# A change to a kernel

A Trainium2 kernel in Tile for eight cores. Each change is traced through the code before it is run; then its result is given, and at the end why.

## The inputs

From the reference program:

~~~python
D_MODEL = 1024
BATCH = 1
SEQ = 1024
DEPTH = 2
N_A = DEPTH // 2
N_B = DEPTH - N_A
LRU_WIDTH = D_MODEL
LRU_HEADS = 8
LRU_BLOCK = LRU_WIDTH // LRU_HEADS
LRU_CONV = 4
LRU_C = 8.0
N_HEADS = 8
HEAD_DIM = D_MODEL // N_HEADS
Q_BLOCK = 128
D_FF = 3 * D_MODEL
FFN_CONV = 3
DN_ALPHA = (2 * DEPTH) ** 0.25
DN_BETA = (8 * DEPTH) ** -0.25
LN_EPS = 1e-5
kernel_name = "yoco_rglru_stickbreak_convffn_deepnorm"
_drawn_inputs = setup_float32
def setup_float32(seed: int = 0) -> dict:
    key = jax.random.key(0)
    ks = jax.random.split(key, 24)
    f32 = jnp.float32
    def nrm(k, shape, fan_in, gain=1.0):
        return jax.random.normal(k, shape, f32) * (gain * fan_in ** -0.5)
    def small(k, shape):
        return 0.01 * jax.random.normal(k, shape, f32)
    W, HD = LRU_WIDTH, N_HEADS * HEAD_DIM
    u = jax.random.uniform(ks[8], (N_A, W), f32, minval=0.9, maxval=0.999)
    s = u ** (1.0 / LRU_C)
    lru_a_param = jnp.log(s) - jnp.log1p(-s)
    kv_w = jnp.concatenate([nrm(ks[11], (D_MODEL, HD), D_MODEL),
                            nrm(ks[12], (D_MODEL, HD), D_MODEL, DN_BETA)], axis=1)
    return {
        "x": jax.random.normal(ks[0], (BATCH, SEQ, D_MODEL), f32),
        "lru_w_in": nrm(ks[1], (N_A, D_MODEL, 2 * W), D_MODEL),
        "lru_b_in": small(ks[2], (N_A, 2 * W)),
        "lru_conv_w": nrm(ks[3], (N_A, LRU_CONV, W), LRU_CONV),
        "lru_conv_b": small(ks[4], (N_A, W)),
        "lru_w_gates": nrm(ks[5], (N_A, LRU_HEADS, LRU_BLOCK, 2 * LRU_BLOCK), LRU_BLOCK),
        "lru_b_gates": small(ks[6], (N_A, LRU_HEADS, 2 * LRU_BLOCK)),
        "lru_a_param": lru_a_param,
        "lru_w_out": nrm(ks[9], (N_A, W, D_MODEL), W, DN_BETA),
        "lru_b_out": small(ks[10], (N_A, D_MODEL)),
        "kv_w": kv_w,
        "attn_w_q": nrm(ks[13], (N_B, D_MODEL, HD), D_MODEL),
        "attn_w_out": nrm(ks[14], (N_B, HD, D_MODEL), HD, DN_BETA),
        "ffn_w_up": nrm(ks[15], (DEPTH, D_MODEL, 2 * D_FF), D_MODEL),
        "ffn_conv_w": nrm(ks[16], (DEPTH, FFN_CONV, 2 * D_FF), FFN_CONV),
        "ffn_conv_b": small(ks[17], (DEPTH, 2 * D_FF)),
        "ffn_w_down": nrm(ks[18], (DEPTH, D_FF, D_MODEL), D_FF, DN_BETA),
        "ln_g": 1.0 + small(ks[19], (DEPTH, 2, D_MODEL)),
        "ln_b": small(ks[20], (DEPTH, 2, D_MODEL)),
    }
def setup_float32(seed=0):
    import zlib
    import numpy as np
    out = dict(_drawn_inputs(seed))
    spreads = {}
    factors = {'lru_b_in': 4.072,
     'lru_conv_b': 4.596,
     'lru_b_gates': 62.106,
     'lru_b_out': 7.919,
     'ffn_conv_b': 8.0,
     'ln_g': 2.688,
     'ln_b': 2.768}
    for name, (base, spread) in spreads.items():
        noise = np.random.default_rng([zlib.crc32(name.encode()), seed]).standard_normal(out[name].shape)
        drawn = base * np.exp(spread * noise) if base else spread * noise
        out[name] = __import__('jax').numpy.asarray(drawn.astype(out[name].dtype))
    for name, factor in factors.items():
        out[name] = (out[name] * factor).astype(out[name].dtype)
    return out
def setup_inputs():
    return {k: jnp.asarray(v).astype(jnp.bfloat16) for k, v in setup_float32(0).items()}
~~~

## The kernel

This version passes the check below.

~~~python
from concourse import mybir
import concourse.bass as bass
from concourse.masks import make_identity
A = mybir.ActivationFunctionType
O = mybir.AluOpType
BF = mybir.dt.bfloat16
F32 = mybir.dt.float32
I32 = mybir.dt.int32
E = mybir.EngineType
GROUPS = [list(range(8))]
ALPHA = 4 ** 0.25
EPS = 1e-5
NH = 2
HT = 512
WT = 3
ON = 64
SCALE = 128 ** -0.5
def input_shard_spec():
    c = ("core_a", "core_b", "hbm")
    return {
        "lru_conv_w": (None, None, c),
        "lru_conv_b": (None, c),
        "lru_w_gates": (None, c, None, None),
        "lru_b_gates": (None, c, None),
        "lru_a_param": (None, c),
        "attn_w_q": (None, None, c),
    }
def kernel(tc, ins, outs):
    nc = tc.nc
    out = outs[0][0]
    x = ins["x"][0]
    V, S, T, P, SY = nc.vector, nc.scalar, nc.tensor, nc.gpsimd, nc.sync
    import contextlib
    with contextlib.ExitStack() as es:
        cp = es.enter_context(tc.sbuf_pool(name="const", bufs=1))
        wp = es.enter_context(tc.sbuf_pool(name="wts", bufs=1))
        ap = es.enter_context(tc.sbuf_pool(name="act", bufs=1))
        tp = es.enter_context(tc.sbuf_pool(name="tmp", bufs=2))
        ps = es.enter_context(tc.psum_pool(name="ps", bufs=1))
        pid = SY.partition_id()
        def psum(tag, bufs, shape, dt=F32):
            return ps.tile(shape, dt, name=tag, tag=tag, bufs=bufs)
        def mmt():
            return psum("mm", 4, [128, 512])
        def tps():
            return psum("tp", 2, [128, 8, 128], BF)
        es.enter_context(tc.manual_schedule(engines={E.PE, E.Activation, E.DVE, E.Pool}))
        def keep_warm(n):
            if n:
                pw = mmt()
                for _ in range(n):
                    T.matmul(pw[:], lhsT=ident[:], rhs=ident[:].unsqueeze(1).to_broadcast([128, 4, 128]), start=True, stop=True)
        ident = cp.tile([128, 128], BF, name="ident")
        make_identity(nc, ident[:])
        w_up, w_dn = [None, None], [None, None]
        def new_dn(l):
            w_dn[l] = [wp.tile([128, 8, 1024], BF, name=f"w_dn{l}{j}", tag=f"w_dn{j}") for j in range(3)]
        new_dn(0)
        xr = []
        def load_x(b):
            t = w_dn[0][1][:, b]
            SY.dma_start(out=t, in_=x[b * 128:(b + 1) * 128, :])
            xr.append(t)
        stgA = cp.tile([10, 128], BF, name="stgA")
        stgB = cp.tile([72, 128], BF, name="stgB")
        stg2 = cp.tile([8, 2, 384], BF, name="stg2")
        S.dma_start(out=stgA[2:6, :], in_=ins["lru_conv_w"][0])
        S.dma_start(out=stgA[6:7, :], in_=ins["lru_conv_b"][:, :])
        S.dma_start(out=stgA[7:9, :], in_=ins["lru_b_gates"][0, 0].rearrange("(h n) -> h n", h=2))
        S.dma_start(out=stgA[9:10, :], in_=ins["lru_a_param"][:, :])
        for b in range(4):
            load_x(b)
        SY.dma_start(out=stgA[0:2, :], in_=ins["lru_b_in"][0].rearrange("(h n) -> h n", h=2)[:, bass.ds(pid * 128, 128)])
        w_in = wp.tile([128, 8, 2, 128], BF, name="w_in", tag="w_in")
        win_v = ins["lru_w_in"][0].rearrange("(a p) (h n) -> p a h n", p=128, h=2)
        for a, b, h in ((0, 4, 1), (4, 8, 1), (0, 8, 0)):
            SY.dma_start(out=w_in[:, a:b, h, :], in_=win_v[:, a:b, h, bass.ds(pid * 128, 128)])
        wg = wp.tile([128, 256], BF, name="wg")
        P.dma_start(out=wg[:], in_=ins["lru_w_gates"][0, 0])
        P.dma_start(out=stgB[0:8, :], in_=ins["lru_b_out"][0].rearrange("(a n) -> a n", a=8))
        P.dma_start(out=stgB[8:40, :], in_=ins["ln_g"].rearrange("l i (a n) -> (l i a) n", a=8))
        P.dma_start(out=stgB[40:72, :], in_=ins["ln_b"].rearrange("l i (a n) -> (l i a) n", a=8))
        for b in range(4, 8):
            load_x(b)
        xo_r = ap.tile([128, 1024], BF, name="xo_r", tag="xr", bufs=4)
        for h in range(NH):
            SY.dma_start(out=xo_r[h * 64:(h + 1) * 64, :], in_=x[bass.ds(pid * 64 + h * 512, 64), :])
        SY.dma_start(out=stg2[0:6], in_=ins["ffn_conv_w"].rearrange("l k (h n) -> (l k) h n", h=2)[:, :, bass.ds(pid * 384, 384)])
        SY.dma_start(out=stg2[6:8], in_=ins["ffn_conv_b"].rearrange("l (h n) -> l h n", h=2)[:, :, bass.ds(pid * 384, 384)])
        flight = []
        DEP = mybir.DependencyInfo(mybir.DependencyClass.Sync, mybir.DependencyReason.DATA)
        def wload(dst, src, depth=3, after=None):
            d = SY.dma_start(out=dst, in_=src)
            if after is not None:
                tc.add_manual_dep(d.ins, after.ins.name, DEP, reason="load pacing")
            if len(flight) >= depth:
                tc.add_manual_dep(d.ins, flight[-depth].ins.name, DEP, reason="load pacing")
            flight.append(d)
        def load_k(dst, src, step, depth=3, aa=None, after=None):
            for a in aa or range(0, dst.shape[1], step):
                wload(dst[:, a:a + step], src[:, a:a + step], depth, after)
        w_out = wp.tile([128, 8, 1024], BF, name="w_out", tag="w_1k")
        load_k(w_out, ins["lru_w_out"][0].rearrange("(a p) n -> p a n", p=128), 1)
        def load_up(l, n=8, after=None):
            t = wp.tile([128, 8, 2, 384], BF, name=f"w_up{l}", tag="w_up")
            v = ins["ffn_w_up"][l].rearrange("(a p) (h n) -> p a h n", p=128, h=2)
            w_up[l] = t
            def piece(i, after=None):
                a, h = i // 2 * 2, i % 2
                wload(t[:, a:a + 2, h, :], v[:, a:a + 2, h, bass.ds(pid * 384, 384)], after=after)
            for i in range(n):
                piece(i)
            return piece
        def load_dn(l, j, **kw):
            load_k(w_dn[l][j], ins["ffn_w_down"][l].rearrange("(r j p) n -> j p r n", j=3, p=128)[j], 1, 3 + l, **kw)
        up_piece = load_up(0, 1)
        xT = [w_dn[0][2][:, h * 4:h * 4 + 4, :].rearrange("p a (b n) -> p (a b) n", b=2) for h in range(NH)]
        ones = cp.tile([128, 128], BF, name="ones")
        P.memset(ones[:], 1.0 / 1024)
        maskneg = cp.tile([128, 128], BF, name="maskneg")
        P.memset(maskneg[:], 0.0)
        P.affine_select(out=maskneg[:], in_=maskneg[:], pattern=[[-1, 128]], compare_op=O.is_gt,
                        fill=-1e30, base=0, channel_multiplier=1)
        zeros = cp.tile([128, 1], F32, name="zeros")
        tab = cp.tile([128, 1], F32, name="tab")
        P.memset(zeros[:], 0.0)
        xb = tp.tile([128, 3 + 1024], BF, name="xb", tag="pb")
        P.memset(xb[:, 0:3], 0.0)
        comm = {}
        def open_comm(bufs, n):
            cm = tc.collective(replica_groups=GROUPS, shared_outs=[b[:] for b in bufs], sems=n)
            comm["cm"], comm["cc"], comm["i"] = cm, cm.__enter__(), 0
        def close_comm():
            comm["cm"].__exit__(None, None, None)
        def exchange(dst, src, **kw):
            cc = comm["cc"]
            sem = cc.sems[comm["i"]]
            comm["i"] += 1
            n = cc.remote_dma_broadcast_einops(dst, src, remote_sem=sem, **kw)
            cc.wait_inc(sem, n, acquire=[dst])
        def table(func):
            S.activation(out=tab[:], in_=zeros[:], func=func)
        def transpose_x(b, eng):
            pt = [tps(), psum("mm", 4, [128, 8, 128], BF)] if eng is S else [tps()] * 2
            for a in range(8):
                T.transpose(pt[a // 4][:, a], xr[b][:, a * 128:(a + 1) * 128], ident[:])
            dst = xT[b // 4][:, :, (b % 4) * 128:(b % 4) * 128 + 128]
            V.tensor_copy(out=dst[:, 0:4], in_=pt[0][:, 0:4])
            (S.copy if eng is S else eng.tensor_copy)(out=dst[:, 4:8], in_=pt[1][:, 4:8])
        parA = cp.tile([128, 10], F32, name="parA")
        parB = cp.tile([128, 72], F32, name="parB")
        par2 = cp.tile([128, 6, 8], F32, name="par2")
        B_Y, B_X, CW, CB, BGI, BGR, APM = 0, 1, 2, 6, 7, 8, 9
        LG, LB = 8, 40
        def col(i, n=1):
            return parA[:, i:i + n]
        der = cp.tile([128, 8], F32, name="der")
        dg = tp.tile([128, 4, 128], BF, name="dg", tag="ge")
        def params_a():
            pt = tps()
            T.transpose(pt[:, 0, 0:10], stgA[:], ident[0:10, 0:10])
            V.tensor_copy(out=parA[:], in_=pt[:, 0, 0:10])
        def params_der():
            S.activation(out=der[:, 2:3], in_=col(APM), func=A.Softplus, scale=-1.0)
            V.tensor_scalar(out=der[:, 3:5], in0=parA[:, BGI:BGI + 2], scalar1=0.5, scalar2=None, op0=O.mult)
            for k in range(4):
                V.tensor_scalar(out=dg[:, k], in0=ident[:], scalar1=col(CW + k), scalar2=None, op0=O.mult)
            V.tensor_scalar(out=der[:, 1:2], in0=der[:, 2:3], scalar1=-4.0, scalar2=None, op0=O.mult)
        def params_b():
            pt = tps()
            T.transpose(pt[:, 0, 0:72], stgB[:], ident[0:72, 0:72])
            V.tensor_copy(out=parB[:], in_=pt[:, 0, 0:72])
            V.tensor_scalar(out=parB[:, LG:LG + 32], in0=parB[:, LG:LG + 32], scalar1=0.375, scalar2=None, op0=O.mult)
            pt = tps()
            for i in range(6):
                T.transpose(pt[:, 0, i * 8:i * 8 + 8], stg2[:, i // 3, (i % 3) * 128:(i % 3) * 128 + 128], ident[0:8, 0:8])
            V.tensor_copy(out=par2[:].rearrange("p a b -> p (a b)"), in_=pt[:, 0, 0:48])
        hs = tp.tile([128, 1024], F32, name="hs", tag="m_a", bufs=3)
        lru_src = [ap.tile([128, 8, ON], BF, name=f"lru_src{h}", tag=f"f_src{h}0") for h in range(NH)]
        L = [{}, {}]
        def lru_p(h, hh, ks=range(8)):
            if ks[0] == 0:
                L[h]["yx"[hh]] = mmt()
            p = L[h]["yx"[hh]]
            for k in ks:
                T.matmul(p[:], lhsT=w_in[:, k, hh], rhs=xT[h][:, k], start=(k == 0), stop=(k == 7))
        def lru_xb(h):
            S.activation(out=xb[:, 3 + h * HT:3 + (h + 1) * HT], in_=L[h]["x"][:], func=A.Identity, bias=col(B_X))
        def lru_conv(h):
            p = mmt()
            for k in range(4):
                T.matmul(p[:], lhsT=dg[:, k], rhs=xb[:, h * HT + k:h * HT + k + HT], start=(k == 0), stop=(k == 3))
            xc = tp.tile([128, HT], BF, name="xc", tag="ob", bufs=4)
            S.activation(out=xc[:], in_=p[:], func=A.Identity, bias=col(CB))
            L[h]["xc"] = xc
        def lru_gates(h):
            gr, gi = mmt(), mmt()
            T.matmul(gr[:], lhsT=wg[:, 128:256], rhs=L[h]["xc"][:], start=True, stop=True)
            T.matmul(gi[:], lhsT=wg[:, 0:128], rhs=L[h]["xc"][:], start=True, stop=True)
            L[h]["gr"], L[h]["gi"] = gr, gi
        def lru_tanh(h, g, b):
            t = tp.tile([128, HT], F32, name=f"t{g}", tag="acc", bufs=5)
            S.activation(out=t[:], in_=L[h]["g" + g][:], func=A.Tanh, bias=der[:, b:b + 1], scale=0.5)
            L[h]["t" + g] = t
        def lru_a(h):
            av = tp.tile([128, HT], F32, name="av", tag="acc", bufs=5)
            S.activation(out=av[:], in_=L[h]["tr"][:], func=A.Exp, bias=der[:, 1:2], scale=der[:, 1:2])
            L[h]["av"] = av
        def lru_a2(h):
            tr, av = (L[h][n] for n in ("tr", "av"))
            V.scalar_tensor_tensor(out=tr[:], in0=av[:], scalar=-1.0, in1=av[:], op0=O.mult, op1=O.mult)
            V.tensor_scalar(out=tr[:], in0=tr[:], scalar1=1.0, scalar2=0.0, op0=O.add, op1=O.max)
            L[h]["a2"] = tr
        def lru_gx(h):
            gx = tp.tile([128, HT], F32, name="gx", tag="wt", bufs=WT)
            V.scalar_tensor_tensor(out=gx[:], in0=L[h]["ti"][:], scalar=1.0, in1=L[h]["xc"][:], op0=O.add, op1=O.mult)
            L[h]["gx"] = gx
        def lru_sqrt(h):
            a2 = L[h]["a2"]
            S.activation(out=a2[:], in_=a2[:], func=A.Sqrt, scale=0.25)
            if h == 0:
                V.memset(a2[:, 0:1], 0.5)
        def lru_gelu(h):
            yg = tp.tile([128, HT], BF, name="yg", tag="ob", bufs=4)
            S.activation(out=yg[:], in_=L[h]["y"][:], func=A.Gelu_apprx_tanh, bias=col(B_Y))
            L[h]["yg"] = yg
        def lru_scan(h):
            a2, gx, yg = L[h]["a2"], L[h]["gx"], L[h]["yg"]
            V.tensor_tensor(out=gx[:], in0=gx[:], in1=a2[:], op=O.mult)
            hv = hs[:, h * HT:(h + 1) * HT]
            V.tensor_tensor_scan(out=hv, data0=L[h]["av"][:], data1=gx[:],
                                 initial=(0.0 if h == 0 else hs[:, HT - 1:HT]), op0=O.mult, op1=O.add)
            L[h]["last"] = V.tensor_tensor(out=lru_src[h][:].rearrange("p a b -> p (a b)"), in0=hv, in1=yg[:], op=O.mult)
            exchange(lru_dst[h][:], lru_src[h][:], rearrange="R p S f -> S p R f")
        MAGIC = 0x5F3759DF
        bias_t = {}
        def bias_tile(idx):
            if idx not in bias_t:
                bias_t[idx] = tp.tile([128, 8, ON], BF, name=f"lnb{idx}", tag="lnb")
                P.tensor_copy(out=bias_t[idx][:], in_=parB[:, LB + idx * 8:LB + idx * 8 + 8].unsqueeze(2).to_broadcast([128, 8, ON]))
            return bias_t[idx]
        class Norm:
            def __init__(self, pm, res, idx, nm):
                self.pm, self.res, self.idx, self.nm = pm, res, idx, nm
            def sums(self):
                self.yb = tp.tile([128, 8, ON], BF, name="yb")
                self.sq = tp.tile([128, 8, ON], BF, name="sq")
                yb, sq = self.yb, self.sq
                for g in range(2):
                    r = slice(g * 4, g * 4 + 4)
                    V.scalar_tensor_tensor(out=yb[:, r], in0=self.res[:, r], scalar=ALPHA, in1=self.pm[:, r], op0=O.mult, op1=O.add)
                    if g == 0:
                        S.activation(out=sq[:, 0:4], in_=yb[:, 0:4], func=A.Square)
                V.tensor_tensor(out=sq[:, 4:8], in0=yb[:, 4:8], in1=yb[:, 4:8], op=O.mult)
            def stats(self, tag="tp"):
                self.s1 = mmt() if tag == "mm" else psum("tp", 2, [128, 512])
                self.s2 = psum("tp", 2, [128, 512])
                for s, t in ((self.s1, self.yb), (self.s2, self.sq)):
                    for a in range(8):
                        T.matmul(s[:, 0:ON], lhsT=ones[:], rhs=t[:, a], start=(a == 0), stop=(a == 7))
                self.m2 = tp.tile([128, ON], F32, name="m2")
                S.activation(out=self.m2[:], in_=self.s1[:, 0:ON], func=A.Square)
            def root(self, mid=None):
                s1, s2, yb, idx = self.s1[:, 0:ON], self.s2[:, 0:ON], self.yb, self.idx
                m2 = self.m2
                xc = tp.tile([128, 8, ON], F32, name="xcen")
                def centre(a):
                    r = slice(2 * a, 2 * a + 2)
                    V.tensor_tensor(out=xc[:, r], in0=yb[:, r], in1=s1.unsqueeze(1).to_broadcast([128, 2, ON]), op=O.subtract)
                    for i in (2 * a, 2 * a + 1):
                        g = parB[:, LG + idx * 8 + i:LG + idx * 8 + i + 1]
                        if i % 2 == 0 or i == 3:
                            S.activation(out=xc[:, i], in_=xc[:, i], func=A.Copy, scale=g)
                        else:
                            P.tensor_scalar(out=xc[:, i], in0=xc[:, i], scalar1=g, scalar2=None, op0=O.mult)
                vv = tp.tile([128, ON], F32, name="vv")
                r0 = tp.tile([128, ON], I32, name="r0")
                rs = r0[:].bitcast(F32)
                t = tp.tile([128, ON], F32, name="t")
                centre(0)
                V.scalar_tensor_tensor(out=vv[:], in0=s2, scalar=EPS, in1=m2[:], op0=O.add, op1=O.subtract)
                centre(1)
                V.tensor_scalar(out=vv[:], in0=vv[:], scalar1=EPS, scalar2=None, op0=O.max)
                centre(2)
                V.tensor_scalar(out=r0[:], in0=vv[:].bitcast(I32), scalar1=-0.5, scalar2=float(MAGIC), op0=O.mult, op1=O.add)
                if mid:
                    mid()
                centre(3)
                V.tensor_tensor(out=t[:], in0=rs, in1=rs, op=O.mult)
                V.tensor_tensor(out=t[:], in0=t[:], in1=vv[:], op=O.mult)
                V.scalar_tensor_tensor(out=t[:], in0=t[:], scalar=-10.0 / 3, in1=t[:], op0=O.add, op1=O.mult)
                V.scalar_tensor_tensor(out=t[:], in0=t[:], scalar=5.0, in1=rs, op0=O.add, op1=O.mult)
                self.xc, self.t = xc, t
            def mul(self, sl):
                n = sl(self.xc).shape
                t = self.t[:].unsqueeze(1)
                if len(n) == 4:
                    t = t.unsqueeze(1)
                V.tensor_tensor(out=sl(self.sq), in0=sl(self.xc), in1=t.to_broadcast(list(n)), op=O.mult)
        gdst = {}
        def new_gdst(nm, ab):
            for h in range(NH):
                gdst[nm, h] = ap.tile([128, 8, 8, ON], BF, name=f"{nm}{h}", tag=f"xg{ab}{h}")
            return [gdst[nm, h] for h in range(NH)]
        def gather2(ln, h, pieces=1):
            xn = ap.tile([128, 8, ON], BF, name=f"xn{ln.nm}", tag="xn", bufs=4)
            dst = gdst[ln.nm[:2], h]
            bt = bias_tile(ln.idx)
            n = 8 // pieces
            for c in range(pieces):
                r = slice(c * n, c * n + n)
                ln.mul(lambda t: t[:, r])
                ln.last = V.tensor_tensor(out=xn[:, r], in0=ln.sq[:, r], in1=bt[:, r], op=O.add)
                exchange(dst[:, r], xn[:, r], repeat="R p a f -> S p a R f")
            return xn
        class Two:
            def __init__(self):
                self.t = [mmt().rearrange("p (a f) -> p a f", a=8) for _ in range(2)]
            def __getitem__(self, k):
                a = k[1]
                if isinstance(a, int):
                    return self.t[a // 4][:, a % 4]
                return self.t[a.start // 4][:, 0:4]
        def proj_out(w, src, nk, bias=None):
            pm = psum("acc", 2, [128, 8, ON])
            for a in range(8):
                for k in range(nk):
                    T.matmul(pm[:, a], lhsT=w[:, k, a * 128:(a + 1) * 128], rhs=src(k), start=(k == 0),
                             stop=(k == nk - 1 and bias is None))
                if bias is not None:
                    T.matmul(pm[:, a], lhsT=bias, rhs=ident[0:72, a:a + 1].to_broadcast([72, ON]), start=False, stop=True)
            return pm
        ffn_h = {}
        def cw(l, k, hh, j):
            return par2[:, hh * 3 + j, l * 3 + k:l * 3 + k + 1]
        def cb(l, hh, j):
            return par2[:, hh * 3 + j, 6 + l:7 + l]
        def f_bufs(l):
            return [[ap.tile([128, 8, ON], BF, name=f"f_dst{l}{h}{j}", tag=f"f_dst{h}{j}") for j in range(3)] for h in range(NH)]
        class Up:
            def __init__(self, l, h, j, xg, fdst):
                self.a = (l, h, j, xg, fdst)
                self.pu, self.ob = [None, None], [None, None]
            def mm(self, hh, ks=range(8)):
                l, h, j, xg, fdst = self.a
                if ks[0] == 0:
                    self.pu[hh] = mmt()
                pu = self.pu[hh]
                for k in ks:
                    T.matmul(pu[:], lhsT=w_up[l][:, k, hh, j * 128:(j + 1) * 128], rhs=xg[:, k], start=(k == 0), stop=(k == 7))
            def conv(self, hh):
                l, h, j, xg, fdst = self.a
                pu = self.pu[hh]
                w = [cw(l, k, hh, j) for k in range(3)]
                acc = tp.tile([128, HT + 2], F32, name="acc_f", tag="acc", bufs=5)
                n = HT if h else HT + 2
                if h == 0:
                    V.memset(acc[:, HT:], 0.0)
                S.activation(out=acc[:, 0:HT], in_=pu[:], func=A.Identity, bias=cb(l, hh, j), scale=w[2])
                V.scalar_tensor_tensor(out=acc[:, 2:n], in0=pu[:, 0:n - 2], scalar=w[0], in1=acc[:, 2:n], op0=O.mult, op1=O.add)
                m = min(n, HT + 1)
                V.scalar_tensor_tensor(out=acc[:, 1:m], in0=pu[:, 0:m - 1], scalar=w[1], in1=acc[:, 1:m], op0=O.mult, op1=O.add)
                if h == 0:
                    ffn_h[l, hh, j] = ap.tile([128, 2], F32, name=f"hist{l}{hh}{j}")
                    P.tensor_copy(out=ffn_h[l, hh, j][:], in_=acc[:, HT:])
                else:
                    V.tensor_tensor(out=acc[:, 0:2], in0=acc[:, 0:2], in1=ffn_h[l, hh, j][:], op=O.add)
                self.ob[hh] = acc
            def post(self):
                l, h, j, xg, fdst = self.a
                src = ap.tile([128, 8, ON], BF, name=f"f_src{l}{h}{j}", tag=f"f_src{h}{j}")
                ge = tp.tile([128, HT], BF, name="ge")
                S.activation(out=ge[:], in_=self.ob[0][:, 0:HT], func=A.Gelu_apprx_tanh)
                eng = V if (h, j) == (1, 2) else P
                eng.tensor_tensor(out=src[:].rearrange("p a b -> p (a b)"), in0=ge[:], in1=self.ob[1][:, 0:HT], op=O.mult)
                exchange(fdst[h][j][:], src[:], rearrange="R p S f -> S p R f")
            def rest(self):
                self.conv(0)
                self.conv(1)
                self.post()
            def all(self):
                self.mm(0)
                self.mm(1)
                self.rest()
        def down(l, dst, js, pm=None, aa=range(8), two=False):
            first = pm is None
            if first:
                pm = Two() if two else psum("acc", 2, [128, 8, ON])
            for a in aa:
                for j in js:
                    for R in range(8):
                        T.matmul(pm[:, a], lhsT=w_dn[l][j][:, R, a * 128:(a + 1) * 128], rhs=dst[j][:, R],
                                 start=(first and a in ((0, 4) if two else (0,)) and j == 0 and R == 0), stop=(j == 2 and R == 7), skip_group_check=True)
            return pm
        QTT = ap.tile([128, 2, HT], BF, name="QTT", tag="xr", bufs=4)
        QT = [QTT[:, h] for h in range(NH)]
        KT = ap.tile([128, 1024], BF, name="KT", tag="xr", bufs=4)
        VV = ap.tile([128, 8, 128], BF, name="VV", tag="xr", bufs=4)
        open_p = {}
        def att_p(key, w, dst, xg, ks=range(8)):
            if ks[0] == 0:
                open_p[key] = mmt()
            p = open_p[key]
            for k in ks:
                T.matmul(p[:], lhsT=w(k), rhs=xg[:, k], start=(k == 0), stop=(k == 7))
            if ks[-1] == 7:
                S.copy(out=dst, in_=p[:])
        def att_k(h, xg, ks=range(8)):
            att_p(("k", h), lambda k: w_kv[:, k, 0], KT[:, h * HT:(h + 1) * HT], xg, ks)
        def att_q(h, xg, ks=range(8)):
            att_p(("q", h), lambda k: w_q[:, k], QT[h], xg, ks)
        def att_v(h, xg, ts=range(4)):
            if ts[0] == 0:
                open_p["v", h] = mmt()
            pv = open_p["v", h]
            for t in ts:
                for k in range(8):
                    T.matmul(pv[:, t * 128:(t + 1) * 128], lhsT=xg[:, k, 2 * t:2 * t + 2, :], rhs=w_kv[:, k, 1],
                             start=(k == 0), stop=(k == 7))
            if ts[-1] == 3:
                S.copy(out=VV[:, h * 4:h * 4 + 4].rearrange("p a b -> p (a b)"), in_=pv[:])
        att = {}
        def att_z(i):
            h, qi = i // 4, i % 4
            kv = (i + 1) * 128
            qT = QT[h][:, qi * 128:(qi + 1) * 128]
            m = tp.tile([128, 1024], F32, name="m_a", tag="m_a", bufs=3)
            for c0 in reversed(range(0, kv, 512)):
                c1 = min(c0 + 512, kv)
                pz = mmt()
                if c1 == kv:
                    d0 = kv - 128
                    T.matmul(pz[:, d0 - c0:c1 - c0], lhsT=ident[:], rhs=maskneg[:], start=True, stop=False)
                    T.matmul(pz[:, d0 - c0:c1 - c0], lhsT=qT, rhs=KT[:, d0:c1], start=False, stop=True)
                    if d0 > c0:
                        T.matmul(pz[:, 0:d0 - c0], lhsT=qT, rhs=KT[:, c0:d0], start=True, stop=True)
                else:
                    T.matmul(pz[:], lhsT=qT, rhs=KT[:, c0:c1], start=True, stop=True)
                S.activation(out=m[:, c0:c1], in_=pz[:, 0:c1 - c0], func=A.Sigmoid, scale=-SCALE)
            att[i] = m
        def att_s(i, c0, c1, sub):
            kv = (i + 1) * 128
            if c1 == kv:
                pb = tp.tile([128, 1032], F32, name="pb", tag="pb")
                wt = tp.tile([128, 1024], BF, name="wt", tag="wt", bufs=WT)
                att[i] = (att[i], pb, wt)
                V.memset(pb[:, kv:kv + 1], 1.0)
            m, pb, wt = att[i]
            V.tensor_tensor_scan(out=pb[:, c0:c1][:, ::-1], data0=m[:, c0:c1][:, ::-1], data1=zeros[:, 0:1].to_broadcast([128, c1 - c0]),
                                 initial=(1.0 if c1 == kv else pb[:, c1:c1 + 1]), op0=O.mult, op1=O.add)
            if sub is not None:
                att_d(i, c0, c1, sub)
        def att_d(i, c0, c1, sub):
            m, pb, wt = att[i]
            sub.tensor_tensor(out=wt[:, c0:c1], in0=pb[:, c0 + 1:c1 + 1], in1=pb[:, c0:c1], op=O.subtract)
        def att_t(i, t0=0, t1=None):
            n = i + 1
            t1 = n if t1 is None else t1
            if t1 == n:
                att["T", i] = tp.tile([128, 8, 128], BF, name="wT")
            pt = tps()
            for t in range(t0, t1):
                T.transpose(pt[:, t], att[i][2][:, t * 128:(t + 1) * 128], ident[:])
            S.copy(out=att["T", i][:, t0:t1], in_=pt[:, t0:t1])
        def att_o(i, po):
            qi = i % 4
            pof = po[:].rearrange("p a b -> p (a b)")
            for t in reversed(range(i + 1)):
                T.matmul(pof[:, qi * 128:(qi + 1) * 128], lhsT=VV[:, t], rhs=att["T", i][:, t], start=(t == i), stop=(t == 0))
        def att_send(h, po):
            src = ap.tile([128, 8, ON], BF, name=f"at_src{h}", tag=f"f_src{h}1")
            att["send"] = S.copy(out=src[:], in_=po[:])
            exchange(at_dst[h][:], src[:], rearrange="R p S f -> S p R f")
        lru_dst = [ap.tile([128, 8, ON], BF, name=f"lru_dst{h}") for h in range(NH)]
        xa, xb_g = new_gdst("xa", "A"), new_gdst("xb", "B")
        fdst = f_bufs(0)
        at_dst = [ap.tile([128, 8, ON], BF, name="at_dst0"), lru_dst[0]]
        open_comm(lru_dst + xa + fdst[0] + fdst[1] + xb_g + at_dst[:1], 16)
        keep_warm(8)
        for b in range(4):
            transpose_x(b, S)
            if b < 3:
                keep_warm(1)
            if b == 1:
                params_a()
        params_der()
        lru_p(0, 1)
        lru_xb(0)
        table(A.Tanh)
        lru_p(0, 0, range(4))
        lru_conv(0)
        transpose_x(4, V)
        transpose_x(5, V)
        lru_gates(0)
        lru_p(0, 0, range(4, 8))
        lru_tanh(0, "r", 4)
        lru_a(0)
        lru_tanh(0, "i", 3)
        lru_a2(0)
        transpose_x(6, V)
        lru_gx(0)
        lru_sqrt(0)
        transpose_x(7, S)
        lru_gelu(0)
        keep_warm(4)
        lru_scan(0)
        for i in range(1, 8):
            up_piece(i, L[0]["last"])
        load_dn(0, 0, aa=range(4))
        lru_p(1, 1)
        lru_xb(1)
        params_b()
        pt = tps()
        for a in range(8):
            T.transpose(pt[:, a], xo_r[:, a * 128:(a + 1) * 128], ident[:])
        xoT = ap.tile([128, 8, 128], BF, name="xoT", tag="xr", bufs=4)
        V.tensor_copy(out=xoT[:], in_=pt[:])
        bias_tile(0)
        lru_conv(1)
        lru_p(1, 0, range(4))
        lru_gates(1)
        res = [xoT[:, :, h * 64:(h + 1) * 64] for h in range(NH)]
        pm = proj_out(w_out, lambda k: lru_dst[0][:, k, :], 8, bias=stgB[:])
        lru_tanh(1, "r", 4)
        lru_tanh(1, "i", 3)
        table(A.Exp)
        lru_p(1, 0, range(4, 8))
        lru_gx(1)
        n0 = Norm(pm, res[0], 0, "xa0")
        n0.sums()
        n0.stats()
        n0.root()
        res[0] = gather2(n0, 0, 2)
        load_dn(0, 0, aa=range(4, 8), after=n0.last)
        load_dn(0, 1)
        load_dn(0, 2)
        w_q = wp.tile([128, 8, 128], BF, name="w_q")
        load_k(w_q, ins["attn_w_q"][0].rearrange("(a p) n -> p a n", p=128), 4)
        w_kv = wp.tile([128, 8, 2, 128], BF, name="w_kv", tag="w_in")
        kv_v = ins["kv_w"].rearrange("(a p) (h n) -> p a h n", p=128, h=2)
        for h in range(2):
            for a in (0, 4):
                wload(w_kv[:, a:a + 4, h, :], kv_v[:, a:a + 4, h, bass.ds(pid * 128, 128)])
        w_o = wp.tile([128, 8, 1024], BF, name="w_o", tag="w_1k")
        load_k(w_o, ins["attn_w_out"][0].rearrange("(a p) n -> p a n", p=128), 1)
        load_up(1)
        lru_a(1)
        lru_a2(1)
        lru_sqrt(1)
        lru_gelu(1)
        lru_scan(1)
        keep_warm(20)
        bias_tile(1)
        def up(l, h, j):
            return Up(l, h, j, (xc_g if l else xa)[h], fdst)
        u00, u01 = up(0, 0, 0), up(0, 0, 1)
        u00.mm(0)
        u00.conv(0)
        u00.mm(1)
        pm = proj_out(w_out, lambda k: lru_dst[1][:, k, :], 8, bias=stgB[:])
        n1 = Norm(pm, res[1], 0, "xa1")
        n1.sums()
        u01.mm(0, range(4))
        n1.stats()
        n1.root()
        u01.mm(0, range(4, 8))
        res[1] = gather2(n1, 1, 2)
        u00.conv(1)
        u00.post()
        u01.mm(1)
        u01.rest()
        up(0, 0, 2).all()
        up(0, 1, 0).all()
        pm = down(0, fdst[0], (0, 1))
        down(0, fdst[0], (2,), pm)
        n0 = Norm(pm, res[0], 1, "xb0")
        n0.sums()
        u11, u12 = up(0, 1, 1), up(0, 1, 2)
        u11.mm(0, range(4))
        n0.stats()
        n0.root()
        u11.mm(0, range(4, 8))
        u11.mm(1)
        res[0] = gather2(n0, 0)
        bias_tile(2)
        u11.rest()
        u12.all()
        table(A.Sigmoid)
        pm = down(0, fdst[1], (0,), two=True)
        att_k(0, xb_g[0])
        down(0, fdst[1], (1,), pm)
        down(0, fdst[1], (2,), pm)
        n1 = Norm(pm, res[1], 1, "xb1")
        n1.sums()
        att_q(0, xb_g[0], range(4))
        n1.stats()
        n1.root(lambda: att_q(0, xb_g[0], range(4, 8)))
        att_v(0, xb_g[0], range(2))
        res[1] = gather2(n1, 1, 2)
        for i in range(4):
            att_z(i)
        att_v(0, xb_g[0], range(2, 4))
        for i in range(4):
            att_s(i, 0, i * 128 + 128, P if i < 3 else V)
        po = psum("acc", 2, [128, 8, ON])
        keep_warm(3)
        att_t(0)
        keep_warm(1)
        att_t(1)
        att_o(0, po)
        keep_warm(1)
        att_o(1, po)
        keep_warm(3)
        att_t(2)
        att_k(1, xb_g[1], range(2))
        att_t(3)
        att_o(2, po)
        att_k(1, xb_g[1], range(2, 5))
        att_o(3, po)
        att_send(0, po)
        att_k(1, xb_g[1], range(5, 8))
        att_q(1, xb_g[1])
        close_comm()
        new_dn(1)
        load_dn(1, 0, aa=range(4), after=n1.last)
        load_dn(1, 0, aa=range(4, 8), after=att["send"])
        load_dn(1, 1, aa=range(5), after=att["send"])
        xc_g = new_gdst("xc", "A")
        open_comm(at_dst[1:] + xc_g[:1], 3)
        pm = proj_out(w_o, lambda k: at_dst[0][:, k, :], 8)
        n0 = Norm(pm, res[0], 2, "xc0")
        n0.sums()
        n0.stats("mm")
        n0.root()
        res[0] = gather2(n0, 0, 2)
        load_dn(1, 1, aa=range(5, 8), after=n0.last)
        load_dn(1, 2, after=n0.last)
        att_z(4)
        att_z(5)
        att_z(6)
        att_s(4, 512, 640, P)
        att_s(4, 0, 512, P)
        att_v(1, xb_g[1])
        att_z(7)
        po = psum("acc", 2, [128, 8, ON])
        fdst = f_bufs(1)
        u00, u01, u02 = (up(1, 0, j) for j in range(3))
        u00.mm(0, range(4))
        att_t(4)
        table(A.Gelu_apprx_tanh)
        att_s(5, 512, 768, P)
        att_s(5, 0, 512, P)
        att_s(6, 512, 896, P)
        att_s(6, 0, 512, P)
        att_s(7, 512, 1024, P)
        att_s(7, 0, 512, V)
        att_o(4, po)
        u00.mm(0, range(4, 8))
        att_t(5)
        u00.mm(1, range(4))
        att_o(5, po)
        u00.conv(0)
        att_t(6)
        u00.mm(1, range(4, 8))
        att_t(7, 4, 8)
        att_o(6, po)
        att_t(7, 0, 4)
        u01.mm(0, range(4))
        att_o(7, po)
        att_send(1, po)
        close_comm()
        fin = [ap.tile([128, 8, 512], BF, name=f"fin{h}", tag=f"xgB{h}") for h in range(NH)]
        open_comm(xc_g[1:] + fdst[0] + fdst[1] + fin, 12)
        u00.conv(1)
        u00.post()
        u01.mm(0, range(4, 8))
        u01.conv(0)
        u01.mm(1, range(4))
        pm = proj_out(w_o, lambda k: at_dst[1][:, k, :], 8)
        n1 = Norm(pm, res[1], 2, "xc1")
        n1.sums()
        u01.mm(1, range(4, 8))
        n1.stats()
        n1.root()
        res[1] = gather2(n1, 1, 2)
        u01.conv(1)
        u01.post()
        u02.all()
        pm0 = down(1, fdst[0], (0,))
        up(1, 1, 0).all()
        up(1, 1, 1).all()
        down(1, fdst[0], (1,), pm0)
        u12 = up(1, 1, 2)
        u12.all()
        down(1, fdst[0], (2,), pm0)
        bias_tile(3)
        def norm2(h, pm):
            return Norm(pm, res[h], 3, f"xd{h}")
        def rows(h, n):
            xn = ap.tile([128, 8, ON], BF, name=f"xn{n.nm}", tag="xn", bufs=4)
            frt = ap.tile([128, 512], BF, name=f"fr{h}", tag="xr", bufs=4)
            xw = xn[:].rearrange("p (v u) f -> p v u f", u=2)
            xv = xn[:].rearrange("p (v u) f -> p v (u f)", u=2)
            sq, bt = (t[:].rearrange("p (u v) f -> p v u f", u=2) for t in (n.sq, bias_tile(3)))
            for c in range(2):
                n.mul(lambda t: t[:].rearrange("p (u v) f -> p v u f", u=2)[:, 2 * c:2 * c + 2])
                V.tensor_tensor(out=xw[:, 2 * c:2 * c + 2], in0=sq[:, 2 * c:2 * c + 2], in1=bt[:, 2 * c:2 * c + 2], op=O.add)
            yield
            for c in range(2):
                pt = tps()
                for v in range(2):
                    T.transpose(pt[:, v], xv[:, 2 * c + v], ident[:])
                fc = frt[:, c * 256:c * 256 + 256]
                if c == 0:
                    S.copy(out=fc, in_=pt[:, 0:2].rearrange("p a b -> p (a b)"))
                else:
                    V.tensor_copy(out=fc, in_=pt[:, 0:2].rearrange("p a b -> p (a b)"))
                send_out(h, frt, c)
            yield
        def send_out(h, frt, c):
            cs = slice(c * 256, c * 256 + 256)
            exchange(fin[h][:, :, cs], frt[:, cs], repeat="R p c -> S p R c")
            for u in range(2):
                o = u * 512 + c * 256
                SY.dma_start(out=out[h * HT:(h + 1) * HT, o:o + 256].rearrange("(s f) c -> f s c", s=8),
                             in_=fin[h][u * 64:(u + 1) * 64, :, cs])
        n0 = norm2(0, pm0)
        n0.sums()
        pm = down(1, fdst[1], (0,), two=True)
        n0.stats()
        n0.root()
        down(1, fdst[1], (1,), pm)
        down(1, fdst[1], (2,), pm, aa=range(2))
        r0 = rows(0, n0)
        next(r0)
        next(r0)
        down(1, fdst[1], (2,), pm, aa=range(2, 8))
        n1 = norm2(1, pm)
        n1.sums()
        n1.stats()
        n1.root()
        r1 = rows(1, n1)
        next(r1)
        next(r1)
        close_comm()
~~~

## The check

Each version is built for the chip and then run in the instruction-level simulator with its race detector on. The run must end, and the outputs must be finite and agree with the reference within bounds. A version can fail by a data race, a semaphore race, a deadlock, NaN or inf, wrong values, a read of memory that it has not written, or a refusal by the build. The simulator fills memory that was never written with NaN and refuses most reads of bytes that still belong to an earlier tile. Tile gives a tile its slot at its first write; tiles of one tag take their slots in the order in which the code first writes them, while other ready work may be reordered; a deadlock over slots is found when the kernel is built.

## Change 1, to the kernel above

~~~diff
--- before.py
+++ after.py
@@ -457,7 +457,7 @@
             n = i + 1
             t1 = n if t1 is None else t1
             if t1 == n:
-                att["T", i] = tp.tile([128, 8, 128], BF, name="wT")
+                att["T", i] = tp.tile([128, 8, 128], BF, name="wT", bufs=3)
             pt = tps()
             for t in range(t0, t1):
                 T.transpose(pt[:, t], att[i][2][:, t * 128:(t + 1) * 128], ident[:])
@@ -588,38 +588,35 @@
         table(A.Sigmoid)
         pm = down(0, fdst[1], (0,), two=True)
         att_k(0, xb_g[0])
-        down(0, fdst[1], (1,), pm)
-        down(0, fdst[1], (2,), pm)
+        att_q(0, xb_g[0])
+        down(0, fdst[1], (1,), pm, aa=range(3))
+        att_z(0)
+        att_z(1)
+        down(0, fdst[1], (1,), pm, aa=range(3, 6))
+        att_z(2)
+        down(0, fdst[1], (1,), pm, aa=range(6, 8))
+        att_z(3)
+        for i in range(3):
+            att_s(i, 0, i * 128 + 128, P)
+        down(0, fdst[1], (2,), pm, aa=range(4))
+        att_t(0)
+        att_s(3, 0, 512, V)
+        down(0, fdst[1], (2,), pm, aa=range(4, 8))
         n1 = Norm(pm, res[1], 1, "xb1")
         n1.sums()
-        att_q(0, xb_g[0], range(4))
+        att_v(0, xb_g[0], range(2))
         n1.stats()
-        n1.root(lambda: att_q(0, xb_g[0], range(4, 8)))
-        att_v(0, xb_g[0], range(2))
-        res[1] = gather2(n1, 1, 2)
-        for i in range(4):
-            att_z(i)
-        att_v(0, xb_g[0], range(2, 4))
-        for i in range(4):
-            att_s(i, 0, i * 128 + 128, P if i < 3 else V)
+        n1.root(lambda: att_v(0, xb_g[0], range(2, 4)))
         po = psum("acc", 2, [128, 8, ON])
-        keep_warm(3)
-        att_t(0)
-        keep_warm(1)
         att_t(1)
+        att_t(2)
         att_o(0, po)
-        keep_warm(1)
         att_o(1, po)
-        keep_warm(3)
-        att_t(2)
-        att_k(1, xb_g[1], range(2))
         att_t(3)
         att_o(2, po)
-        att_k(1, xb_g[1], range(2, 5))
         att_o(3, po)
         att_send(0, po)
-        att_k(1, xb_g[1], range(5, 8))
-        att_q(1, xb_g[1])
+        res[1] = gather2(n1, 1, 2)
         close_comm()
         new_dn(1)
         load_dn(1, 0, aa=range(4), after=n1.last)
@@ -630,17 +627,20 @@
         pm = proj_out(w_o, lambda k: at_dst[0][:, k, :], 8)
         n0 = Norm(pm, res[0], 2, "xc0")
         n0.sums()
+        att_k(1, xb_g[1], range(4))
         n0.stats("mm")
-        n0.root()
+        n0.root(lambda: att_k(1, xb_g[1], range(4, 8)))
+        att_q(1, xb_g[1])
         res[0] = gather2(n0, 0, 2)
         load_dn(1, 1, aa=range(5, 8), after=n0.last)
         load_dn(1, 2, after=n0.last)
+        att_v(1, xb_g[1], range(2))
         att_z(4)
         att_z(5)
+        att_v(1, xb_g[1], range(2, 4))
         att_z(6)
         att_s(4, 512, 640, P)
         att_s(4, 0, 512, P)
-        att_v(1, xb_g[1])
         att_z(7)
         po = psum("acc", 2, [128, 8, ON])
         fdst = f_bufs(1)
~~~

### Trace

1. The diff, hunk by hunk.
- Hunk 1: tag `wT` (SBUF pool `tmp`, [128,8,128] bf16) goes from 2 to 3 slots.
- Hunk 2: `att_q(0)`, `att_z(0..3)`, `att_s(0..3)` and `att_t(0)` move in among the `down(0, fdst[1], ...)` pieces. `att_v(0)` moves around `n1.stats`/`n1.root`. The `keep_warm` calls go. `gather2(n1, 1, 2)` moves behind `att_send(0, po)`. `att_k(1)` and `att_q(1)` leave. Tags touched: `mm` (4), `tp` (2), `m_a` (3), `pb` (2), `wt` (3), `wT`, `xr` (4), `acc`, and the collective's semaphore order.
- Hunk 3: `att_k(1)` and `att_q(1)` enter the second collective around `n0.stats("mm")`/`root`. `att_v(1)` is split around `att_z(4..5)`.

2. Tag `mm` in hunk 2. `down(..., two=True)` builds `Two()`, which takes two `mmt()` tiles, T0 and T1. The first writes are at `a=0` and `a=4`, and both stay live until `n1.sums()` reads them. Two slots remain. In write order come K0, Q0, z0, z1, z2, z3, each one tile since `kv` ≤ 512. Each is released by one ScalarE instruction: `S.copy(out=dst, in_=p[:])` for K0 and Q0, the Sigmoid for z. Q0 needs no release of K0. z0 needs K0's copy and z1 needs Q0's copy, both traced earlier. z2 needs sigmoid 0 and z3 needs sigmoid 1. The matmul side closes; whether each sigmoid obtains its `m` tile is step 3.

3. Tag `m_a`, 3 slots. `hs` is released after `lru_scan(1)`. m0, m1 and m2 take the three slots. m3, written by the sigmoid of `att_z(3)`, needs m0 released. Does its reader come later in the code? `att_s(0, ...)` holds `tensor_tensor_scan(out=pb..., data0=m...)` on VectorE, traced after `att_z(3)`. It depends on sigmoid 0, a `pb` slot and the `V.memset`, not on sigmoid 3. VectorE's earlier work is `u12.rest()`, which needs nothing of attention. The `pb` slots: `xb` is long dead. pb0 and pb1 are free, and pb2 needs `att_d(0)` on GpSimd, which needs only scan 0 and wt0. So scan 0 runs, m0 is freed, sigmoid 3 runs. No cycle.

4. Tag `wt`, 3 slots. The `gx` tiles are dead. wt0..wt2 are written by `att_d(0..2)` on GpSimd. wt3 is written by `V.tensor_tensor` in `att_s(3, 0, 512, V)` and needs wt0 released. Its readers are the transposes of `att_t(0)`, traced just before on TensorE, after `down(..., (2,), pm, aa=range(4))`. That `down` needs `fdst[1][2]` from `u12.post()`, whose product runs on VectorE for `(h, j) == (1, 2)` ahead of all scans. pb3 needs `att_d(1)`, which holds wt1. `n1.sums()` follows on VectorE behind a subtraction that can complete.

5. Tag `tp`, 2 slots. The `xb0` statistics s1 and s2 are released by `n0.root()`. `att_t(0)` takes one tile, released by `S.copy(out=att["T", i]...)`, which stands behind sigmoid 3 on ScalarE; step 3 frees that. `n1.stats()` takes s1 and s2, the second needing that copy. `att_t(1)` can take the slot of s2, which is read once for `vv`. `centre` writes `xcen` (2 slots; the `xb0` one was consumed by `gather2(n0, 0)`). `att_t(2)` can take that of s1: `centre(3)` on VectorE and the Square. None of these waits on TensorE work after the statistics.

6. `att_v(0)`. `pv` is the next `mm` tile after z3 and is served by z2's release. `t=0,1` write columns 0:256 and `t=2,3` write 256:512 inside `mid()`. No other matmul writes that bank in between, since it is a live tile. Each `t` runs `k=0..7` to its end before the next `start`. The Trainium skill, PSUM — Partial Sum Buffer, states that a first matmul clears bits and not data, so finished columns survive. The copy into `VV[:, 0:4]` is traced before `att_o(0)`.

7. `Two` accumulation. Start flags fall only at `a` in (0,4), `j==0`, `R==0`. The new pieces pass `pm`, so `first` is false. `aa` covers 0-2, 3-5, 6-7 for `j=1` and 0-3, 4-7 for `j=2`: each `a` once. The interleaved z and transpose starts hit other banks, because T0 and T1 are live.

8. Tag `wT`, 3 slots. wT0..wT2 are written before `att_o(0)`, exactly three. wT3 needs wT0, read by `att_o(0)`, traced before `att_t(3)`. With 2 slots wT2's copy would have waited on `att_o(0)`. The growth is 8×128×2 = 2048 bytes per partition. The collective and builder reserves are not printed, so the SBUF total cannot be formed; this stays open.

9. Tag `xr`, 4 slots, and the earlier first write of `QTT`. Written so far: `xo_r` (dead after its transposes) and `xoT` (live as `res[1]` until `xa1` sums, long past). The new write order is `KT`, `QTT`, `VV`, as before. `KT` and `QTT` use the two fresh slots and `VV` takes `xo_r`'s.

10. Delayed `gather2(n1, 1, 2)`. It reads `n1.xc`, `n1.t` and `n1.sq`, and no `Norm` is traced in between to claim those tags. `bias_tile(1)` is cached, and `lnb` holds 1 and 2. The exchange count in collective 1 is 2 + 4 + 6 + 1 + 2 + 1 = 16, equal to `sems=16`; each exchange still draws its own semaphore. `n1.last` is set before `load_dn(1, 0, ..., after=n1.last)`. Every reader of `w_dn[0]` precedes `new_dn(1)`.

11. Reads of `xb_g[1]`. They now all lie after `close_comm()`, behind `cc.wait_inc(sem, n, acquire=[dst])` for both halves `dst[:, 0:4]` and `dst[:, 4:8]`. The buffer's tag `xgB1` is reused only by `fin[1]` in the third collective, after `att_send(1)`, whose chain includes `att_v(1)`. The second collective shares `at_dst[1:]` and `xc_g[0]` (tag `xgA0`), neither aliasing it.

12. Tag `mm` in hunk 3. The write order is K1, s1 (`stats("mm")`), Q1, V1, then two tiles each for z4..z7. K1 is open from `k=0..3` to `k=4..7` with s1 in another bank. K1 and s1 find free slots, z3 being released by its sigmoid and T0 and T1 by `n1.sums()`. Q1 and V1 fill four. z4's first tile needs K1's copy, and its second needs s1 (`centre(3)`). z5's first needs Q1's copy. z5's second needs the oldest remaining slot: V1 is still open until `att_v(1, range(2, 4))`, traced after it. Does that block? Slots come from the free pool, and z4's first tile is released by its sigmoid, traced earlier, so three slots rotate beside V1. `u00.pu[0]` later holds one slot only after V1 is copied.

13. `m_a` there: m4, m5 and m6 need m1..m3, already scanned. m7 follows `att_s(4, ...)`. `att_z(4)` reads `KT[:, 0:640]` and `QT[1]`, both copied earlier in code order. `VV[:, 4:8]` is copied before `att_o(4)`.

14. Weighing. No slot cycle, unwritten read or clashing start flag was found, and no operand is new to its engine. The riskiest new access is z5's second `mm` tile while V1 is open, closed by the release at `S.activation(out=m[:, c0:c1], ...)` of z4. The open risk is the 2048 extra bytes of SBUF, which would be a refusal by the build. The version is expected to pass.

Verdict before the run: it passes the check (chance of passing: 66 in 100).

### Result

The version passed the check.

## Why change 1 passed

A near version deadlocked:

~~~text
concourse.bass_interp.DeadlockException: Deadlock detected!
Tile wt_1445 (needed by I-1448, InstTensorTensor from kernel.py::455) is waiting for a slot of tag 'wt' (without tag= or offset=, a tile's tag is its name) of pool 'tmp' (bufs=3); all of that tag's slots are held by wt_1430, wt_1435, wt_1440.
If the tiles on a line above must be live at the same time, raise bufs= for their tag or give some of them another tag.
Core 0, ins I-1515, InstTensorScalarPtr from kernel.py::251 deadlocked waiting for instruction I-1448, InstTensorTensor from kernel.py::455 to start in instruction I-1515
[cut]
~~~

From that version to this one:

~~~diff
--- before.py
+++ after.py
@@ -458,5 +458,5 @@
             t1 = n if t1 is None else t1
             if t1 == n:
-                att["T", i] = tp.tile([128, 8, 128], BF, name="wT")
+                att["T", i] = tp.tile([128, 8, 128], BF, name="wT", bufs=3)
             pt = tps()
             for t in range(t0, t1):
@@ -597,7 +597,10 @@
         down(0, fdst[1], (1,), pm, aa=range(6, 8))
         att_z(3)
-        for i in range(4):
-            att_s(i, 0, i * 128 + 128, P if i < 3 else V)
-        down(0, fdst[1], (2,), pm)
+        for i in range(3):
+            att_s(i, 0, i * 128 + 128, P)
+        down(0, fdst[1], (2,), pm, aa=range(4))
+        att_t(0)
+        att_s(3, 0, 512, V)
+        down(0, fdst[1], (2,), pm, aa=range(4, 8))
         n1 = Norm(pm, res[1], 1, "xb1")
         n1.sums()
@@ -606,10 +609,11 @@
         n1.root(lambda: att_v(0, xb_g[0], range(2, 4)))
         po = psum("acc", 2, [128, 8, ON])
-        att_t(0)
         att_t(1)
         att_t(2)
+        att_o(0, po)
+        att_o(1, po)
         att_t(3)
-        for i in range(4):
-            att_o(i, po)
+        att_o(2, po)
+        att_o(3, po)
         att_send(0, po)
         res[1] = gather2(n1, 1, 2)
~~~

The easiest place to break was tag `wt`, three slots (`WT = 3`) for four query blocks. The near version's message names it: `wt_1445`, needed by I-1448, waits while `wt_1430`, `wt_1435` and `wt_1440` hold every slot, and I-1515 waits for I-1448 to start. Line 455 is the `sub.tensor_tensor` of `att_d` and line 251 the `V.scalar_tensor_tensor` of `sums`, so I-1448, which writes the fourth `wt` tile, is the VectorE subtraction of `att_s(3, ...)`, and I-1515 is a `V.scalar_tensor_tensor` of `n1.sums()`. The first `wt` tile is released only by the transposes of `att_t(0)`. In the near version those stood on TensorE behind `n1.stats()`, which needs `n1.sums()`, which stands on VectorE behind the blocked subtraction: a cycle.

The rule comes from the code and the message: under `tc.manual_schedule` each listed engine keeps code order, so a fourth tile of a three-slot tag needs at least one of the first three tiles to have readers that depend on nothing queued behind the fourth write. Here `att_t(0)` precedes `att_s(3, 0, 512, V)` and its transposes wait only on `down(..., aa=range(4))`, `att_d(0)` and a `tp` slot that `n0.root()` has already released. The original kernel wrote four `wt` tiles too, but after `n1.sums()` and `n1.stats()`.

Tag `wT` changes in the same diff: `bufs=3` holds wT0 to wT2, and `att_o(0, po)` precedes `att_t(3)`. The message does not name `wT`, and the code shows no cycle there on two slots: the transposes of `att_t(2)` and `att_t(3)` need only the `tp` tiles freed by the copies into wT0 and wT1, so `att_o(0, po)` is still reached and wT2's copy merely waits for it (not run).

On a chip. No chip run of this version is shown, and a pass in the simulator leaves that open.

The trace in hindsight. Step 4 decided it: wt3 needs wt0, and the transposes of `att_t(0)` come before the VectorE subtraction without depending on `n1.sums()`. Steps 3 and 8 closed `m_a` and `wT`; in step 3 the scan that frees m0 is traced after the waiting sigmoid, but it runs on another engine and does not depend on it. The final weighing named z5's second `mm` tile as the riskiest access; the near run shows tag `wt` was the place that broke. Step 12's rotation of three `mm` slots beside the open V1 rested on allocation from a free pool, and the pass bears it out. Step 8 left the SBUF total open because the reserves are not printed; the build accepted the extra 2048 bytes per partition.

To carry over. When work is moved under a manual schedule so that more tiles of a tag are written than it has slots, find a reader that frees one of the held slots and check that nothing it waits for, on any engine, stands behind the blocked write in that write's own queue.
